# A change to a kernel

A Trainium2 kernel in Tile. Each change is traced through the code before it is run; then its result is given, and at the end why.

## The reference

~~~python
import math
import jax, jax.numpy as jnp
from jax import lax
import numpy as np
D_MODEL = 1024
BATCH = 1
SEQ = 512
DEPTH = 2
HEAD_DIM = 64
N_HEADS_DSWA = 8
DSWA_GROUPS = ((128, 1), (512, 4), (2048, 16))
N_HEADS_DIFF = 4
DIFF_VDIM = 2 * HEAD_DIM
WIDTH_DSWA = N_HEADS_DSWA * HEAD_DIM
WIDTH_DIFF = N_HEADS_DIFF * DIFF_VDIM
MIX_WIDTH = WIDTH_DSWA + WIDTH_DIFF
IN_SPLITS = (WIDTH_DSWA,) * 4 + (WIDTH_DIFF,) * 4
IN_COLS = sum(IN_SPLITS)
ROPE_THETA = 500000.0
ROPE_DIM = HEAD_DIM // 4
PLE_DIM = 256
Q_BLOCK = 128
RMS_EPS = 1e-6
SUBLN_EPS = 1e-5
kernel_name = "hymba_dswa_diffattn_ple"
def rmsnorm(x, g, eps=RMS_EPS):
    xf = x.astype(jnp.float32)
    y = xf * lax.rsqrt(jnp.mean(xf * xf, axis=-1, keepdims=True) + eps)
    return (y * g.astype(jnp.float32)).astype(x.dtype)
def rope_partial(x, pos):
    half = ROPE_DIM // 2
    inv = jnp.power(ROPE_THETA, -jnp.arange(half, dtype=jnp.float32) * (2.0 / ROPE_DIM))
    ang = pos.astype(jnp.float32)[:, None] * inv[None, :]
    cos, sin = jnp.cos(ang), jnp.sin(ang)
    xr = x[..., :ROPE_DIM].astype(jnp.float32)
    x1, x2 = xr[..., :half], xr[..., half:]
    rot = jnp.concatenate([x1 * cos - x2 * sin, x2 * cos + x1 * sin], axis=-1).astype(x.dtype)
    return jnp.concatenate([rot, x[..., ROPE_DIM:]], axis=-1)
def dilated_window_group(q, k, v, window, dilation):
    b, h, s, dh = q.shape
    w = window // dilation
    unit = w * dilation
    sp = -(-s // unit) * unit
    L = sp // dilation
    nb = L // w
    def to_blocks(t):
        t = jnp.pad(t, ((0, 0), (0, 0), (0, sp - s), (0, 0)))
        t = t.reshape(b, h, L, dilation, dh).swapaxes(2, 3)
        return t.reshape(b, h, dilation, nb, w, dh)
    def with_prev(t):
        prev = jnp.pad(t[:, :, :, :-1], ((0, 0), (0, 0), (0, 0), (1, 0), (0, 0), (0, 0)))
        return jnp.concatenate([prev, t], axis=4)
    qb = to_blocks(q)
    kc = with_prev(to_blocks(k))
    vc = with_prev(to_blocks(v))
    sc = jnp.einsum('bhrnqd,bhrnkd->bhrnqk', qb, kc).astype(jnp.float32) * (dh ** -0.5)
    i = jnp.arange(w)[:, None]
    j = jnp.arange(2 * w)[None, :]
    dist = w + i - j
    band = (dist >= 0) & (dist <= w)
    mask = band[None] & ((jnp.arange(nb)[:, None, None] > 0) | (j >= w)[None])
    sc = jnp.where(mask, sc, -jnp.inf)
    m = jnp.max(sc, axis=-1, keepdims=True)
    e = jnp.exp(sc - m)
    den = jnp.sum(e, axis=-1)
    o = jnp.einsum('bhrnqk,bhrnkd->bhrnqd', e, vc.astype(jnp.float32)) / den[..., None]
    lse = m[..., 0] + jnp.log(den)
    def from_blocks(t):
        rest = t.shape[5:]
        t = t.reshape((b, h, dilation, L) + rest).swapaxes(2, 3)
        return t.reshape((b, h, sp) + rest)[:, :, :s]
    return from_blocks(o), from_blocks(lse)
def dilated_attention(q, k, v):
    outs, lses = [], []
    for window, dilation in DSWA_GROUPS:
        o, lse = dilated_window_group(q, k, v, window, dilation)
        outs.append(o)
        lses.append(lse)
    wts = jax.nn.softmax(jnp.stack(lses, axis=0), axis=0)
    return jnp.sum(wts[..., None] * jnp.stack(outs, axis=0), axis=0).astype(q.dtype)
def diff_attention(q, k, v, lam, lambda_init, subln_gain):
    b, h, _, s, dh = q.shape
    nq = s // Q_BLOCK
    qb = q.reshape(b, h, 2, nq, Q_BLOCK, dh).transpose(3, 0, 1, 2, 4, 5)
    kpos = jnp.arange(s)
    def block(args):
        qblk, idx = args
        qpos = idx * Q_BLOCK + jnp.arange(Q_BLOCK)
        sc = jnp.einsum('bhcqd,bhckd->bhcqk', qblk, k).astype(jnp.float32) * (dh ** -0.5)
        causal = kpos[None, :] <= qpos[:, None]
        pr = jax.nn.softmax(jnp.where(causal, sc, -jnp.inf), axis=-1)
        a = pr[:, :, 0] - lam * pr[:, :, 1]
        return jnp.einsum('bhqk,bhkd->bhqd', a.astype(v.dtype), v)
    o = lax.map(block, (qb, jnp.arange(nq)))
    o = o.transpose(1, 2, 0, 3, 4).reshape(b, h, s, DIFF_VDIM)
    return rmsnorm(o, subln_gain, SUBLN_EPS) * (1.0 - lambda_init)
def hybrid_layer(h, p_i, layer_idx, norm_gain, w_in, w_out, lq1, lk1, lq2, lk2,
                 subln_gain, ple_norm_gain, w_ple_gate, w_ple):
    b, s, _ = h.shape
    pos = jnp.arange(s)
    u = rmsnorm(h, norm_gain) @ w_in
    qa, ka, va, ga, qd, kd, vd, gd = jnp.split(u, list(np.cumsum(IN_SPLITS)[:-1]), axis=-1)
    def heads_a(t):
        return t.reshape(b, s, N_HEADS_DSWA, HEAD_DIM).transpose(0, 2, 1, 3)
    qa_h = rope_partial(heads_a(qa), pos)
    ka_h = rope_partial(heads_a(ka), pos)
    oa = dilated_attention(qa_h, ka_h, heads_a(va))
    oa = oa.transpose(0, 2, 1, 3).reshape(b, s, WIDTH_DSWA)
    def heads_b(t):
        return t.reshape(b, s, N_HEADS_DIFF, 2, HEAD_DIM).transpose(0, 2, 3, 1, 4)
    qd_h = rope_partial(heads_b(qd), pos)
    kd_h = rope_partial(heads_b(kd), pos)
    vd_h = vd.reshape(b, s, N_HEADS_DIFF, DIFF_VDIM).transpose(0, 2, 1, 3)
    lambda_init = 0.8 - 0.6 * math.exp(-0.3 * layer_idx)
    lam = (jnp.exp(jnp.sum(lq1.astype(jnp.float32) * lk1.astype(jnp.float32)))
           - jnp.exp(jnp.sum(lq2.astype(jnp.float32) * lk2.astype(jnp.float32)))
           + lambda_init)
    od = diff_attention(qd_h, kd_h, vd_h, lam, lambda_init, subln_gain)
    od = od.transpose(0, 2, 1, 3).reshape(b, s, WIDTH_DIFF)
    y = jnp.concatenate([oa * jax.nn.silu(ga), od * jax.nn.silu(gd)], axis=-1) @ w_out
    h = h + y
    gate = jax.nn.sigmoid(rmsnorm(h, ple_norm_gain) @ w_ple_gate)
    return h + (p_i @ w_ple) * gate
def setup_inputs(seed: int = 0) -> dict:
    key = jax.random.key(seed)
    ks = jax.random.split(key, 16)
    f32 = jnp.float32
    nrm = lambda k, shape, scale: jax.random.normal(k, shape, f32) * scale
    return {
        "x": nrm(ks[0], (BATCH, SEQ, D_MODEL), 1.0),
        "p": nrm(ks[1], (DEPTH, BATCH, SEQ, PLE_DIM), 1.0),
        "attn_norm_gain": 1.0 + nrm(ks[2], (DEPTH, D_MODEL), 0.02),
        "w_in": nrm(ks[3], (DEPTH, D_MODEL, IN_COLS), D_MODEL ** -0.5),
        "w_out": nrm(ks[4], (DEPTH, MIX_WIDTH, D_MODEL), MIX_WIDTH ** -0.5),
        "lambda_q1": nrm(ks[5], (DEPTH, HEAD_DIM), 0.1),
        "lambda_k1": nrm(ks[6], (DEPTH, HEAD_DIM), 0.1),
        "lambda_q2": nrm(ks[7], (DEPTH, HEAD_DIM), 0.1),
        "lambda_k2": nrm(ks[8], (DEPTH, HEAD_DIM), 0.1),
        "subln_gain": 1.0 + nrm(ks[9], (DEPTH, DIFF_VDIM), 0.02),
        "ple_norm_gain": 1.0 + nrm(ks[10], (DEPTH, D_MODEL), 0.02),
        "w_ple_gate": nrm(ks[11], (DEPTH, D_MODEL, D_MODEL), D_MODEL ** -0.5),
        "w_ple": nrm(ks[12], (DEPTH, PLE_DIM, D_MODEL), 0.5 * PLE_DIM ** -0.5),
        "final_norm_gain": 1.0 + nrm(ks[13], (D_MODEL,), 0.02),
    }
def reference(x, p, attn_norm_gain, w_in, w_out, lambda_q1, lambda_k1, lambda_q2,
              lambda_k2, subln_gain, ple_norm_gain, w_ple_gate, w_ple, final_norm_gain):
    h = x
    for i in range(DEPTH):
        h = hybrid_layer(h, p[i], i, attn_norm_gain[i], w_in[i], w_out[i],
                         lambda_q1[i], lambda_k1[i], lambda_q2[i], lambda_k2[i],
                         subln_gain[i], ple_norm_gain[i], w_ple_gate[i], w_ple[i])
    return rmsnorm(h, final_norm_gain)
_drawn_inputs = setup_inputs
def setup_inputs(seed=0):
    import zlib
    import numpy as np
    out = dict(_drawn_inputs(seed))
    spreads = {}
    factors = {'attn_norm_gain': 3.275,
     'subln_gain': 6.817,
     'ple_norm_gain': 8.0,
     'final_norm_gain': 2.745}
    for name, (base, spread) in spreads.items():
        noise = np.random.default_rng([zlib.crc32(name.encode()), seed]).standard_normal(out[name].shape)
        drawn = base * np.exp(spread * noise) if base else spread * noise
        out[name] = __import__('jax').numpy.asarray(drawn.astype(out[name].dtype))
    for name, factor in factors.items():
        out[name] = (out[name] * factor).astype(out[name].dtype)
    return out
~~~

## The kernel

This version passes the check below. Parts that the changes do not touch are left out, as marked.

~~~python
import bisect
import math
import numpy as np
import concourse.bass as bass
from concourse import mybir
from concourse.masks import make_identity
F32 = mybir.dt.float32
F32R = mybir.dt.float32r
AF = mybir.ActivationFunctionType
OP = mybir.AluOpType
PSUM = bass.MemoryType.PSUM
DRAM = bass.MemoryType.DRAM
D = 1024
S = 512
DEPTH = 2
HD = 64
PLE = 256
T = S // 128
KB = D // 128
ROPE_THETA = 500000.0
ROPE_DIM = 16
NEG = -1.0e30
EPS = 1e-6
SUB_EPS = 1e-5
QOFF = [0, 128, 384, 768]
UNITS = 48
def const_tables():
# ... lines 28 to 42 left out
    mult = (((dist >= 0) & (dist <= 128)).astype(np.int64) + ((dist >= 0) & (dist % 4 == 0))
            + ((dist >= 0) & (dist % 16 == 0)))
    ma = np.where(mult > 0, 8.0 * np.log(np.maximum(mult, 1)), NEG).astype(np.float32)
    md = np.where(dist >= 0, 0.0, NEG).astype(np.float32)
    return np.ascontiguousarray(np.stack([c, s, ma, md], axis=1))
class Plan:
    def __init__(self):
        self.pieces, self.items = [], []
    def pe(self, t, us, f, *a):
        self.pieces.append((t, len(self.pieces), us, f, a))
    def at(self, t, us, f, *a):
        self.items.append((t, us, f, a))
    def run(self, machine):
        clock, places, times, todo = 0.0, [], [], []
        for t, n, us, f, a in sorted(self.pieces, key=lambda x: x[:2]):
            todo.append((clock, 0, n, f, a))
            places.append(t)
            clock += us
            times.append(clock)
        for n, (t, us, f, a) in enumerate(self.items):
            i = bisect.bisect_right(places, t)
            todo.append(((times[i - 1] if i else 6.0 * t) + us, 1, n, f, a))
        for _, _, _, f, a in sorted(todo, key=lambda x: x[:3]):
            machine.call += 1
            f(*a)
class Machine:
    def __init__(self, nc):
        self.log, self.call = [], 0
        self.eng = {"PE": nc.tensor, "ACT": nc.scalar, "DVE": nc.vector, "POOL": nc.gpsimd, "SP": nc.sync}
    def proxy(self, e):
        return Proxy(self, e)
    @staticmethod
    def region(ap):
# ... lines 76 to 89 left out
        runs = [off]
        for st, n in free[:-1]:
            if st:
                runs = [r + st * i for r in runs for i in range(n)]
        n = free[-1][1] if free[-1][0] else 1
        m = 0
        for r in runs:
            m |= ((1 << n) - 1) << r
        return (p0 // 32, (p0 + np_ + 31) // 32), m
    def add(self, e, op, args, kw):
        outs = [args[0]] + ([kw["accum_out"]] if kw.get("accum_out") is not None else [])
        ins = [a for a in list(args[1:]) + [v for k, v in kw.items() if k != "accum_out"]
               if hasattr(a, "ap") and hasattr(a, "offset")]
        self.log.append((e, op, args, kw, outs, ins, self.call))
    @staticmethod
    def cost(e, op, args, kw):
# ... lines 106 to 109 left out
        aps = [a for a in args[1:] if hasattr(a, "ap")]
        acc = kw.get("accum_out") is not None
        if e == "PE":
            if op == "transpose":
# ... lines 114 to 117 left out
        if e == "ACT":
            by_row = any(hasattr(kw.get(k), "ap") for k in ("scale", "bias"))
            t = 0.18 + 0.00084 * n + (0.19 if acc else 0.0) + (0.1 if by_row else 0.0)
        elif e == "DVE":
            two = sum(a.space != PSUM and a.free_size() == n for a in aps) >= 2
# ... lines 123 to 128 left out
            else:
                t = 0.15 + 0.00106 * n + (0.08 if acc else 0.0)
        else:
            t = 0.6 if n <= 1 else 1.0 if n <= 8 else 0.1 + 0.0026 * n
        return t, t + 0.08
    def accesses(self, x):
        e, op, args, kw, outs, ins, call = x
        todo = []
        for aps, w in ((ins, False), (outs, True)):
            for a in aps:
                if a.space == DRAM and not a.name.startswith("hsave"):
# ... lines 140 to 150 left out
        if e == "PE":
            todo.append(((outs[0].name, "sums"), 1, True))
        return todo
    def schedule(self):
# ... lines 155 to 164 left out
        N = len(nodes)
# ... lines 166 to 173 left out
        for i, n in enumerate(nodes):
            dep = set()
            for j in n:
                todo = self.accesses(log[j])
                for k, m, w in todo:
                    for p, mp, wp in seen.get(k, ()):
                        if (w or wp) and mp & m:
                            dep.add(p)
                for k, m, w in todo:
                    lst = seen.setdefault(k, [])
# ... lines 184 to 198 left out
        def lag(i):
            c = done[i]
            return c[0] + 2.0 + c[1] / 200e3 if isinstance(c, tuple) else c
# ... lines 202 to 233 left out
                landed.append(fin)
            else:
                fin = t + done[i]
            for s in succ[i]:
                if eng[s] == "PE":
                    r = t + busy[i] if e == "PE" else fin + MARGIN
                else:
                    r = fin
                ready_at[s] = max(ready_at[s], r)
                left[s] -= 1
                if not left[s]:
                    waiting[eng[s]].append(s)
        self.model = (max(free.values()), order, nodes, eng, busy, preds)
        return [j for _, _, i in order for j in nodes[i]]
    def replay(self):
        for i in self.schedule():
            e, op, args, kw = self.log[i][:4]
            getattr(self.eng[e], op)(*args, **kw)
class Proxy:
    def __init__(self, machine, e):
        self.machine, self.e = machine, e
    def __getattr__(self, op):
        def call(*args, **kw):
            self.machine.add(self.e, op, args, kw)
        return call
START = 8.0
MARGIN = 1.5
SEQ = ["vd", "d0", "d1", "va", "a0", "a1", "gd", "ga", "o0", "o1", "p0", "p1"]
QD = [7.6, 8.6, 9.6, 10.6, 11.6, 12.6, 13.6, 14.6]
QA = [19.6, 20.6, 21.6, 22.6, 23.6, 24.6, 25.6, 26.6]
LT, LP, LO = 1.5, 2.15, 1.3
PASSES = ((0, 0), (0, 1), (1, 0))
TO = [0, 512, 896, 1152]
def trunk(tc, x, p, w_in, w_out, w_gate, w_ple, final_gain, tables, xt, gt, lams, sub, out):
    nc = tc.nc
    x2 = x.rearrange("b s d -> (b s) d")
    out2 = out.rearrange("b s d -> (b s) d")
    M = Machine(nc)
    ACT, DVE, POOL, SPQ, PE = (M.proxy(e) for e in ("ACT", "DVE", "POOL", "SP", "PE"))
    mm = PE.matmul
    with tc.tile_pool(name="sb", bufs=1) as sb, tc.tile_pool(name="ps", bufs=1, space=PSUM) as psp, \
            tc.tile_pool(name="dr", bufs=1, space=DRAM) as drp:
        XY = [sb.tile([128, 16 * 512], F32R, name=f"xy{i}") for i in range(2)]
        NPAIR = 5
        RING = sb.tile([128, NPAIR, 2, 2, 512], F32R, name="ring")
        NSTG = 3
        STG = sb.tile([128, NSTG, 2, 512], F32, name="stg")
        QK = sb.tile([128, 2, 6, 512], F32R, name="qk")
        NT = sb.tile([128, 3, 512], F32R, name="nt")
        FR = sb.tile([128, 12 * 512], F32, name="fr")
        PT = sb.tile([128, 2, 1280], F32R, name="pt")
        OF = sb.tile([128, 8, 512], F32, name="of")
        MISC = sb.tile([128, 3, 512], F32, name="misc")
        CT = sb.tile([128, 4, 512], F32, name="ct")
        CR = sb.tile([128, 3, 512], F32, name="cr")
        GT = sb.tile([128, DEPTH * 2 * KB], F32, name="gt")
        IDT = sb.tile([128, 128], F32, name="idt")
        ST = sb.tile([128, 192], F32, name="st")
        hsave = drp.tile([D, S], F32, name="hsave")
        BANK = [psp.tile([128, 512], F32, name=f"b{i}") for i in range(8)]
        C, SN, MA, MD = (CT[:, i, :] for i in range(4))
        NHALF = ST[:, 0:4]
        LAM = [ST[:, 4 + l:5 + l] for l in range(DEPTH)]
        GSUB = [ST[:, 8 + l:9 + l] for l in range(DEPTH)]
        SS = ST[:, 16:32]
        RS = ST[:, 32:36]
        RS0 = ST[:, 136:140]
        VAR = ST[:, 36:40]
        RF = ST[:, 140:144]
        DST = ST[:, 40:56]
        HST = ST[:, 64:128]
        C0, SN0, RB = (CR[:, i, :] for i in range(3))
        FRB = FR.rearrange("p (b n) -> p b n", n=512)
        def HC(kb):
            return FRB[:, kb, :]
        def H(t, h):
            return FRB[:, t + 8 * (1 - h), :]
        XN = H
        SQ = [FRB[:, 8 + i, :] for i in range(2)]
        ACC = FRB[:, 10, :]
        PB = [FR[:, 1280 * i:1280 * (i + 1)] for i in range(3)]
        RT = [[FR[:, 3840 + 1024 * i + 512 * j:3840 + 1024 * i + 512 * (j + 1)] for j in range(2)]
              for i in range(2)]
        def UT(reg, lo, kb):
            return XY[reg][:, (8 * lo + kb) * 512:(8 * lo + kb + 1) * 512]
        def VD(reg, j):
            return XY[reg][:, j * 1024:(j + 1) * 1024].rearrange("p (h s d) -> p h s d", h=4, s=2)
        def VA(reg, j):
            return XY[reg][:, 4096 + j * 1024:4096 + (j + 1) * 1024].rearrange(
                "p (h s d) -> p h s d", h=8, s=2)
        GN = [OF[:, 2 * i:2 * i + 2, :].rearrange("p a n -> p (a n)") for i in range(2)]
        PTF = OF[:, 4:6, :]
        TH = [OF[:, 6 + i, :] for i in range(2)]
        GP = [OF[:, 2 + i, :] for i in range(2)]
        PLT = [PT[:, i, 0:1024].rearrange("p (k n) -> p k n", k=2) for i in range(2)]
# ... lines 329 to 331 left out
        NWARM = 14
        def bank():
            nbank[0] += 1
            return BANK[2 + (nbank[0] - 1) % 6]
        def move(dst, src):
            SPQ.dma_start(dst.bitcast(F32), src.bitcast(F32))
        loads = []
        def add_pair(t, us, src, hi, lo, eng):
            loads.append((t, us, src, hi, lo, eng))
        def stage(n):
            return OF[:, 4:6, :] if n == NSTG else STG[:, (n - (n > NSTG)) % NSTG]
        def emit_loads():
            order = sorted(range(len(loads)), key=lambda i: loads[i][:2])
            for n, i in enumerate(order):
                t, us, src, hi, lo, eng = loads[i]
                st = stage(n)
                def load(st=st, src=src):
                    SPQ.dma_start(st, src)
                def high(st=st, hi=hi):
                    ACT.activation(hi, st, AF.Copy)
                def low(k, st=st, hi=hi, lo=lo, eng=eng):
                    eng[k].tensor_sub(lo[:, k], st[:, k], hi[:, k])
                if n <= NSTG:
                    at(-10, 54.05 + 0.1 * n, load)
# ... lines 356 to 362 left out
        def chunk(s0, src, k0=0):
            slots = {}
            for r in range(4):
# ... lines 366 to 369 left out
                if s0 == 0:
                    t, us = -10, 62.0 + 0.05 * r
                    eng = [DVE, POOL]
                else:
                    t, us = (s0 - 1.5, 0.0) if r == 0 else (s0 - 1 + 0.25 * r, 0.1)
                    eng = [POOL, POOL] if r < 3 else [DVE, POOL]
                add_pair(t, us, src[row], RING[:, slot, 0], RING[:, slot, 1], eng)
            def w(lo, kb):
                return RING[:, slots[kb // 2], lo, kb % 2, :]
            return w
        nunit = [0]
        def unit(s, w, ureg, kind, idx, done, k0=0, cols=slice(0, 512), length=1.0):
            o = BANK[nunit[0] % 2][:, cols]
            nunit[0] += 1
            def part(i):
                kb = (i + k0) % KB
                for n, (ul, wl) in enumerate(PASSES):
                    if kind == "tok":
                        a, b = UT(ureg, ul, kb)[:, idx * 128:(idx + 1) * 128], w(wl, kb)[:, cols]
                    else:
                        a, b = w(wl, kb)[:, idx * 128:(idx + 1) * 128], UT(ureg, ul, kb)
                    mm(o, a, b, start=(i == 0 and n == 0), stop=(i == KB - 1 and n == 2))
            for i in range(KB):
                pe(s + length * i / 8, 0.648 * length, part, i)
            done(s + 0.99 * length, o)
        def units_by_rows(s0, w, ureg, dones):
            o = [BANK[0], BANK[1], bank(), bank()]
            def part(r, t):
                for kb in (2 * r, 2 * r + 1):
                    for n, (ul, wl) in enumerate(PASSES):
                        mm(o[t], UT(ureg, ul, kb)[:, t * 128:(t + 1) * 128], w(wl, kb),
                           start=(kb == 0 and n == 0), stop=(kb == KB - 1 and n == 2))
            for r in range(4):
                for t in range(T):
                    pe(s0 + r + 0.25 * t, 1.362, part, r, t)
            for t in range(T):
                dones[t](s0 + 3.2 + 0.25 * t, o[t])
        def split(kb, reg, g):
            gain = GT[:, g * KB + kb:g * KB + kb + 1]
            ACT.activation(UT(reg, 0, kb), HC(kb), AF.Copy, scale=gain)
            DVE.scalar_tensor_tensor(UT(reg, 1, kb), HC(kb), gain, UT(reg, 0, kb), op0=OP.mult, op1=OP.subtract)
        def squares(kb):
            to = SQ[kb % 2] if kb else ACC
            ACT.activation(to, HC(kb), AF.Square)
            if kb:
                POOL.tensor_add(ACC, ACC, to)
        def factors(tt, scale):
            b = {}
            def tr():
                b[0] = bank()
                for t in range(T):
                    PE.transpose(b[0][:, t * 128:(t + 1) * 128], ACC[:, t * 128:(t + 1) * 128], IDT)
            def f():
                DVE.tensor_reduce(VAR, b[0].rearrange("p (t n) -> p t n", n=128), axis=mybir.AxisListType.X, op=OP.add)
                DVE.tensor_scalar(VAR, VAR, scale / D, scale * EPS, op0=OP.mult, op1=OP.add)
                POOL.tensor_tensor(RS, VAR, NHALF, op=OP.pow)
            pe(tt, 0.436, tr)
            at(tt, 0.1, f)
        def spread(tt, rs, rot):
            b = {}
            def tr():
                b[0] = bank()
                for t in range(T):
                    PE.transpose(b[0][:, t * 128:(t + 1) * 128], rs[:, t:t + 1].to_broadcast([128, 128]), IDT)
            def f():
                ACT.activation(RB, b[0], AF.Copy)
                if rot:
                    DVE.tensor_mul(C0, C, b[0])
                    DVE.tensor_mul(SN0, SN, b[0])
            pe(tt, 0.436, tr)
            at(tt, 0.1, f)
        def sumsq(t, h):
            ACT.activation(GP[h], H(t, h), AF.Square, scale=1.0 / 32, accum_out=SS[:, 2 * t + h:2 * t + h + 1])
        def rstd(t, to=RS):
            DVE.tensor_scalar(VAR[:, t:t + 1], SS[:, 2 * t:2 * t + 1], SS[:, 2 * t + 1:2 * t + 2],
                              EPS, op0=OP.add, op1=OP.add)
            POOL.tensor_tensor(to[:, t:t + 1], VAR[:, t:t + 1], NHALF[:, 0:1], op=OP.pow)
        def xn(t, h, gain):
            DVE.scalar_tensor_tensor(XN(t, h), H(t, h), RF[:, t:t + 1],
                                     gain[:, 512 * h:512 * (h + 1)], op0=OP.mult, op1=OP.mult)
        def load_gain(i, src):
            SPQ.dma_start(GN[i], src.partition_broadcast(128))
        def setup():
            DVE.memset(PT[:, 0, 0:512].bitcast(F32), 0.0)
            DVE.memset(NHALF, -0.5)
            for i in range(2):
                for e in range(2):
                    POOL.memset(QK[64 - 64 * e:128 - 64 * e, i, 4 + e].bitcast(F32), 0.0)
            ACT.activation(ST[:, 132:136], NHALF, AF.Exp)
            make_identity(nc, IDT)
        def load_gt():
            SPQ.dma_start(GT, gt)
        def load_xt(r):
            SPQ.dma_start(FRB[:, 2 * r:2 * r + 2, :], xt[:, 2 * r:2 * r + 2, :])
        def xt_hi(kb):
            ACT.activation(UT(0, 0, kb), FRB[:, kb, :], AF.Copy, scale=GT[:, kb:kb + 1])
        def xt_lo(kb):
            DVE.scalar_tensor_tensor(UT(0, 1, kb), FRB[:, kb, :], GT[:, kb:kb + 1], UT(0, 0, kb),
                                     op0=OP.mult, op1=OP.subtract)
        X0 = [FR[:, 4096:5120], FR[:, 5120:6144], GN[0], GN[1]]
        def load_x(t):
            SPQ.dma_start(X0[t], x2[t * 128:(t + 1) * 128, :])
        def x_sumsq(t, h):
            v = X0[t][:, 512 * h:512 * h + 512]
            acc = SS[:, 2 * t + h:2 * t + h + 1]
            if h:
                ACT.activation(v, v, AF.Square, scale=1.0 / 32, accum_out=acc)
            else:
                DVE.tensor_tensor_reduce(v, v, v, scale=1.0 / D, scalar=0.0, op0=OP.mult, op1=OP.add,
                                         accum_out=acc)
        def warm_up():
            b = bank()
            for i in range(NWARM):
                mm(b, PT[:, 0, 0:128], PT[:, 0, 0:512], start=(i == 0), stop=(i == NWARM - 1))
        def load_tables(i):
            SPQ.dma_start(CT[:, 2 * i:2 * i + 2, :], tables[:, 2 * i:2 * i + 2, :])
        LR = MISC[:, 0, :].rearrange("p (l a d) -> p l a d", l=DEPTH, a=4)
        def load_lambdas():
            SPQ.dma_start(MISC[:, 0, :], lams.partition_broadcast(128))
            SPQ.dma_start(ST[:, 8:8 + DEPTH], sub)
        def lambdas():
            tmp = ST[:, 128:132]
            prod = MISC[:, 2, 0:256].rearrange("p (l c d) -> p l c d", l=DEPTH, c=2)
            DVE.tensor_mul(prod, LR[:, :, 0::2, :], LR[:, :, 1::2, :])
            DVE.tensor_reduce(tmp, MISC[:, 2, 0:256].rearrange("p (c d) -> p c d", d=HD),
                              axis=mybir.AxisListType.X, op=OP.add)
            ACT.activation(tmp, tmp, AF.Exp)
            for l in range(DEPTH):
                li = 0.8 - 0.6 * math.exp(-0.3 * l)
                DVE.scalar_tensor_tensor(LAM[l], tmp[:, 2 * l + 1:2 * l + 2], -li,
                                         tmp[:, 2 * l:2 * l + 1], op0=OP.add, op1=OP.subtract)
                DVE.tensor_scalar(GSUB[l], GSUB[l], 0.5 * (1.0 - li), None, op0=OP.mult)
        def st(us, f, *a):
            at(-10, 60 + us, f, *a)
        st(-9, setup)
        st(-8.5, load_gt)
        for r in range(4):
            st(-6 + 0.1 * r, load_xt, r)
        at(0, 0.5, load_tables, 0)
        at(0, 0.6, load_tables, 1)
        at(0, 0.7, load_lambdas)
        at(3.5, 0, lambdas)
        pe(-3, 6.0, warm_up)
        for kb in range(KB):
            st(2.0 + 0.1 * kb, xt_hi, kb)
            st(2.05 + 0.1 * kb, xt_lo, kb)
        for t in range(T):
            st(3.0 + 0.3 * t, load_x, t)
            for h in range(2):
                st(3.1 + 0.3 * t, x_sumsq, t, h)
            st(3.2 + 0.3 * t, rstd, t, RS0)
        spread(2.5, RS0, True)
        nP = [0]
        nst = [0]
        def softmax_rows(b, pr, e, mask):
            r = {}
            buf = QK[:, pr % 2]
            q, k1, k2 = buf[:, e], buf[:, 2 + e], buf[:, 4 + e]
            def qk(i):
                if i == 0:
                    r["P"] = PB[nP[0] % 3]
                    nP[0] += 1
                    s = HST[:, 16 * (nst[0] % 4):16 * (nst[0] % 4) + 16]
                    nst[0] += 1
                    r["m"], r["d"], r["r"] = (s[:, 4 * j:4 * j + 4] for j in range(3))
                if i in (0, 2, 3):
                    r["b"] = bank()
                o = r["b"][:, 128:384] if i == 1 else r["b"][:, 0:(i + 1) * 128]
                r[i] = o
                n = (i + 1) * 128
                mm(o, q[:, i * 128:(i + 1) * 128], k1[:, 0:n], start=True, stop=False)
                mm(o, q[:, i * 128:(i + 1) * 128], k2[:, 0:n], start=False, stop=True)
            def pq(i):
                return r["P"][:, QOFF[i]:QOFF[i] + (i + 1) * 128]
            def mx(i):
                DVE.tensor_tensor_reduce(pq(i), r[i], mask[:, 512 - (i + 1) * 128:], scale=-0.125,
                                         scalar=3.0e38, op0=OP.add, op1=OP.min,
                                         accum_out=r["m"][:, i:i + 1])
            def ex(i):
                ACT.activation(pq(i), pq(i), AF.Exp, bias=r["m"][:, i:i + 1], scale=-1.0,
                               accum_out=r["d"][:, i:i + 1])
            def rec():
                DVE.reciprocal(r["r"], r["d"])
            r["rec"] = rec
            for i in range(4):
                pe(b + (0.0, 0.01, 0.13, 0.26)[i], (0.11, 0.22, 0.33, 0.43)[i], qk, i)
                at(b + (0.01, 0.01, 0.13, 0.26)[i], 0.1 + 0.05 * i, mx, i)
                at(b + 0.26, (0.3, 0.7, 1.2, 1.8)[i], ex, i)
            r["pq"] = pq
            return r
        def transposed(tb, r):
            bk = {}
            W, O = [512, 384, 384], [0, 512, 896]
            def tr(g):
                bk[g] = bank()
                c = 0
                for j in ((0,), (1,), (2, 3))[g]:
                    for i in range(j, 4):
                        PE.transpose(bk[g][:, c:c + 128], r["pq"](i)[:, j * 128:(j + 1) * 128], IDT)
                        c += 128
            def hi(g):
                ACT.activation(PT[:, 0, O[g]:O[g] + W[g]], bk[g][:, :W[g]], AF.Copy)
            def lo(g):
                DVE.tensor_sub(PT[:, 1, O[g]:O[g] + W[g]], bk[g][:, :W[g]], PT[:, 0, O[g]:O[g] + W[g]])
# ... lines 574 to 577 left out
        def head_a(l, B, pr, e, vreg):
            b = B + QA[2 * pr + e]
            r = softmax_rows(b, pr, e, MA)
            def norm(i):
                ACT.activation(r["pq"](i), r["pq"](i), AF.Copy, scale=r["r"][:, i:i + 1])
            at(b + 0.26, 2.6, r["rec"])
            for i in range(4):
# ... lines 585 to 587 left out
            def pv(j):
                if j == 0:
                    o[0] = bank()
                v = VA(vreg, j)[:, 2 * pr + e].rearrange("p s d -> p (s d)")
                for lo in range(2):
                    mm(o[0][:, j * 128:], v, PT[:, lo, TO[j]:TO[j] + 512 - j * 128],
                       start=(j == 0 and lo == 0), stop=(j == 3 and lo == 1))
            def ev1():
                ACT.activation(MISC[0:64, e, :], o[0][64:128, :], AF.Copy, scale=0.5)
            def ev2():
                DVE.scalar_tensor_tensor(OF[64 * e:64 * e + 64, pr, :], o[0][0:64, :], 0.5, MISC[0:64, e, :],
                                         op0=OP.mult, op1=OP.add)
            for j in range(4):
                pe(b + LP + 0.05 * j, (0.432, 0.324, 0.216, 0.216)[j], pv, j)
            at(b + LP + 0.15, 0.1, ev1)
            at(b + LP + 0.15, 0.65, ev2)
        def head_d(l, B, pr, vreg):
# ... lines 605 to 607 left out
            def lam():
                r2["rec"]()
                DVE.scalar_tensor_tensor(r2["r"], r1["d"], LAM[l], r2["r"], op0=OP.mult, op1=OP.mult)
                DVE.scalar_tensor_tensor(r1["r"], r1["d"], SUB_EPS, r1["d"], op0=OP.mult, op1=OP.mult)
            def comb(i):
                DVE.scalar_tensor_tensor(r1["pq"](i), r2["pq"](i), r2["r"][:, i:i + 1], r1["pq"](i),
                                         op0=OP.mult, op1=OP.add)
            at(b + 0.26, 2.6, lam)
            for i in range(4):
# ... lines 617 to 619 left out
            def pv(i):
                if i % 2 == 0:
                    o[i // 2] = bank()
                ob = o[i // 2][:, (i % 2) * 256:(i % 2) * 256 + 256]
                for j in range(i + 1):
                    v = VD(vreg, j)[:, pr].rearrange("p s d -> p (s d)")
                    for lo in range(2):
                        c = TO[j] + (i - j) * 128
                        mm(ob, PT[:, lo, c:c + 128], v, start=(j == 0 and lo == 0),
                           stop=(j == i and lo == 1))
# ... lines 630 to 632 left out
            def half(g, s):
                return o[g].rearrange("p (i s d) -> p i s d", i=2, s=2)[:, :, s, :]
            def ev1(g):
                ACT.activation(tmp[:, 2 * g:2 * g + 2, :], half(g, 1), AF.Copy)
            def ev2(g):
                DVE.tensor_add(ot[:, 2 * g:2 * g + 2, :], half(g, 0), tmp[:, 2 * g:2 * g + 2, :])
            def sq(i):
                ACT.activation(jk, ot[:, i, :], AF.Square, accum_out=DST[:, i:i + 1])
            def rs():
                DVE.scalar_tensor_tensor(DST[:, 4:8], DST[:, 0:4], 1.0 / 128, r1["r"], op0=OP.mult, op1=OP.add)
                POOL.tensor_tensor(DST[:, 8:12], DST[:, 4:8], NHALF, op=OP.pow)
            def sc():
                DVE.tensor_mul(ot, ot, DST[:, 8:12].unsqueeze(2).to_broadcast([128, 4, 128]))
            def tr():
                o[2] = bank()
                for i in range(4):
                    PE.transpose(o[2][:, i * 128:(i + 1) * 128], ot[:, i, :], IDT)
            def ev3():
                ACT.activation(OF[:, 4 + pr, :], o[2], AF.Copy, scale=GSUB[l])
            for i in range(4):
                pe(b + LP + 0.07 * i, 0.218 * (i + 1), pv, i)
# ... lines 654 to 663 left out
        SHUF = list(range(8, 16)) + list(range(8)) + list(range(16, 32))
        nrt = [0]
        def qk_done(pr, isk):
            def done(t, o):
                r = {}
                buf = QK[:, pr % 2]
                def rot1():
                    r[0] = RT[nrt[0] % 2]
                    nrt[0] += 1
                    DVE.stream_shuffle(r[0][1], o, SHUF)
                    DVE.tensor_mul(r[0][0], o, C0)
                def rot2():
                    POOL.tensor_mul(r[0][1], r[0][1], SN0)
                    POOL.tensor_add(r[0][0], r[0][0], r[0][1])
                def hi():
                    ACT.activation(NT[:, 2 * isk], r[0][0], AF.Copy)
                def lo():
                    if not isk:
                        DVE.tensor_sub(NT[:, 1], r[0][0], NT[:, 0])
                        return
                    for e in range(2):
                        a = slice(64 * e, 64 * e + 64)
                        DVE.tensor_sub(buf[a, 4 + e], r[0][0][a], NT[a, 2])
                def place_hi():
                    for e in range(2):
                        src = NT[64 * e:64 * e + 64, 2 * isk]
                        move(buf[64 * e:64 * e + 64, 2 * isk + e], src)
                        if isk:
                            move(buf[64 - 64 * e:128 - 64 * e, 2 + e], src)
                def place_lo():
                    for e in range(2):
                        move(buf[64 - 64 * e:128 - 64 * e, e], NT[64 * e:64 * e + 64, 1])
# ... lines 696 to 703 left out
        def v_done(view, nh, rs):
            def done(t, o):
                src = o.rearrange("p (h d) -> p h d", h=nh)
                def hi():
                    ACT.activation(view[:, :, 0, :], src, AF.Copy, scale=rs)
                def lo():
                    DVE.scalar_tensor_tensor(view[:, :, 1, :], src, rs, view[:, :, 0, :],
                                             op0=OP.mult, op1=OP.subtract)
                at(t, 0.05, hi)
                at(t, 0.6, lo)
            return done
        def gate_done(kb, ureg, lo_from):
            def done(t, o):
                sg = MISC[:, 2, :]
                def f():
                    g = RT[1][kb % 2]
                    DVE.tensor_mul(g, o, RB)
                    ACT.activation(sg, g, AF.Tanh, scale=0.5)
                    DVE.scalar_tensor_tensor(sg, sg, 1.0, g, op0=OP.add, op1=OP.mult)
                def g():
                    DVE.tensor_mul(OF[:, kb, :], OF[:, kb, :], sg)
                def hi():
                    ACT.activation(UT(ureg, 0, kb), OF[:, kb, :], AF.Copy)
                def lo():
                    DVE.tensor_sub(UT(ureg, 1, kb), OF[:, kb, :], UT(ureg, 0, kb))
# ... lines 729 to 733 left out
        def wout_done(kb, reg, g):
            def done(s, o):
                def add():
                    DVE.tensor_add(HC(kb), HC(kb), o)
                at(s, 0.05, add)
                at(s, 0.7, split, kb, reg, g)
                at(s, 1.3, squares, kb)
            return done
        def ple_c_done(kb, r, reg, g):
            def done(s, o):
                th, gp = TH[kb % 2], GP[kb % 2]
                def f():
                    DVE.tensor_mul(gp, o, RB)
                    ACT.activation(th, gp, AF.Tanh, scale=0.5)
                    DVE.scalar_tensor_tensor(th, th, 1.0, r[0], op0=OP.add, op1=OP.mult)
                def add():
                    DVE.tensor_add(HC(kb), HC(kb), th)
                def save():
                    SPQ.dma_start(hsave[kb * 128:(kb + 1) * 128, :], HC(kb))
                at(s, 0.05, f)
                at(s, 1.3, add)
                at(s, 2.0, split, kb, reg, g)
                at(s, 2.6, squares, kb)
                at(s, 2.7, save)
            return done
        def ple_done(t, h, r, ht, cols=slice(0, 512)):
            def done(s, o):
                th = TH[t % 2][:, cols]
                hh = H(t, h)[:, cols]
                def f():
                    ACT.activation(th, o, AF.Tanh, scale=RS[:, t:t + 1])
                    DVE.scalar_tensor_tensor(th, th, 1.0, r[0][:, cols], op0=OP.add, op1=OP.mult)
                def g():
                    DVE.tensor_add(hh, ht[0][:, cols], th)
                at(s, 0.05, f)
                at(s, 1.3, g)
                if cols == slice(0, 512):
                    at(s, 1.9, sumsq, t, h)
            return done
        def last_norm(s):
            a, b = slice(0, 256), slice(256, 512)
            acc = [SS[:, 8 + i:9 + i] for i in range(3)]
            t = T - 1
            def first():
                DVE.tensor_scalar(acc[0], SS[:, 2 * t:2 * t + 1], EPS, None, op0=OP.add)
            def half_sumsq(i):
                c = (a, b)[i]
                DVE.tensor_tensor_reduce(TH[t % 2][:, c], H(t, 1)[:, c], H(t, 1)[:, c], scale=1.0 / D,
                                         scalar=acc[i], op0=OP.mult, op1=OP.add, accum_out=acc[i + 1])
            def gained():
                POOL.tensor_mul(XN(t, 0), H(t, 0), GN[0][:, 0:512])
                POOL.tensor_mul(XN(t, 1)[:, a], H(t, 1)[:, a], GN[0][:, 512:768])
            def scale():
                POOL.tensor_tensor(RF[:, t:t + 1], acc[2], NHALF[:, 0:1], op=OP.pow)
            def finish():
                rows = slice(t * 128, (t + 1) * 128)
                DVE.tensor_scalar(XN(t, 1)[:, a], XN(t, 1)[:, a], RF[:, t:t + 1], None, op0=OP.mult)
                SPQ.dma_start(out2[rows, 512:768], XN(t, 1)[:, a])
                ACT.activation(XN(t, 0), XN(t, 0), AF.Copy, scale=RF[:, t:t + 1])
                ACT.dma_start(out2[rows, 0:512], XN(t, 0))
                DVE.scalar_tensor_tensor(XN(t, 1)[:, b], H(t, 1)[:, b], RF[:, t:t + 1], GN[0][:, 768:1024],
                                         op0=OP.mult, op1=OP.mult)
                SPQ.dma_start(out2[rows, 768:1024], XN(t, 1)[:, b])
            at(s, 0.1, first)
            at(s + 0.495, 1.8, half_sumsq, 0)
            at(s + 0.495, 1.9, gained)
            at(s + 0.99, 1.8, half_sumsq, 1)
            at(s + 0.99, 1.9, scale)
            at(s + 0.99, 2.0, finish)
        for l in range(DEPTH):
            B = UNITS * l
            X, Y = l % 2, 1 - l % 2
            wi = w_in[l]
            at_of = {name: B + 4 * i for i, name in enumerate(SEQ)}
            def qk_chunk(name, g):
                s0 = at_of[name]
                w = chunk(s0, wi[CHUNK[name]])
                for n, c in enumerate((0, 2, 1, 3)):
                    unit(s0 + n, w, X, "col", c, qk_done(2 * g + n // 2, n % 2))
            def v_chunk(name, view, nh):
                s0 = at_of[name]
                w = chunk(s0, wi[CHUNK[name]])
                dones = [v_done(view(Y, t), nh, (RS if l else RS0)[:, t:t + 1]) for t in range(T)]
                if name == SEQ[0]:
                    units_by_rows(s0, w, X, dones)
                    return
                for t in range(T):
                    unit(s0 + t, w, X, "tok", t, dones[t])
            def g_chunk(name, kb0):
                s0 = at_of[name]
                w = chunk(s0, wi[CHUNK[name]])
                for i in range(4):
                    unit(s0 + i, w, X, "col", i, gate_done(kb0 + i, Y, B + QA[7] + LP + 0.2))
            def o_chunk(name, h):
                s0 = at_of[name]
                w = chunk(s0, w_out[l, h], 4)
                for c in range(4):
                    unit(s0 + c, w, Y, "col", c, wout_done(4 * h + c, X, 2 * l + 1), 4)
                if h:
                    factors(s0 + 4.45, 4.0 if l else 1.0)
                    if l == 0:
                        spread(s0 + 4.8, RS, False)
            def p_chunk(name, h):
                s0 = at_of[name]
                w = chunk(s0, w_gate[l, h])
                for t in range(T):
                    r, ht = {}, {}
                    def ple_mm(t=t, r=r, l=l):
                        r[0] = bank()
                        n = 0
                        tt = slice(t * 128, (t + 1) * 128)
                        for kb in range(2):
                            for ul, wl in PASSES:
                                if l == 0:
                                    a, b = QK[:, h, 2 * wl + kb, tt], PLT[ul][:, kb, :]
                                else:
                                    a, b = PLT[ul][:, kb, tt], QK[:, h, 2 * wl + kb, :]
                                mm(r[0], a, b, start=(n == 0), stop=(n == 5))
                                n += 1
                    def h_tr(t=t, ht=ht):
                        ht[0] = bank()
                        for k in range(4):
                            PE.transpose(ht[0][:, k * 128:(k + 1) * 128],
                                         HC(4 * h + k)[:, t * 128:(t + 1) * 128], IDT)
# ... lines 858 to 870 left out
                    if h:
                        def fin(t=t):
                            rstd(t, RF)
                            for k in range(2):
                                xn(t, k, GN[0])
                                SPQ.dma_start(out2[t * 128:(t + 1) * 128, 512 * k:512 * k + 512], XN(t, k))
                        at(e, 2.6, fin)
                if h and l + 1 < DEPTH:
                    factors(s0 + 5.4, 1.0)
                    spread(s0 + 6.3, RS, True)
            for name in SEQ:
                if name == "vd":
# ... lines 883 to 892 left out
                    g_chunk(name, 0)
                elif name[0] == "o":
                    o_chunk(name, int(name[1]))
                else:
                    p_chunk(name, int(name[1]))
            for pr in range(4):
                head_d(l, B, pr, Y)
                for e in range(2):
                    head_a(l, B, pr, e, Y)
            def reload(t, l=l):
                SPQ.dma_start(FRB[:, 2 * t:2 * t + 2, :], xt[:, 2 * t:2 * t + 2, :] if l == 0 else
                              hsave[256 * t:256 * t + 256].rearrange("(b p) n -> p b n", p=128))
            for t in range(T):
                at(B + 29.6 + 0.1 * t, 0, reload, t)
            def load_p(l=l):
                SPQ.dma_start(PTF, p[l])
            def p_hi(kb):
                ACT.activation(PLT[0][:, kb, :], PTF[:, kb, :], AF.Copy, scale=0.5)
            def p_lo(kb):
                DVE.scalar_tensor_tensor(PLT[1][:, kb, :], PTF[:, kb, :], 0.5, PLT[0][:, kb, :],
                                         op0=OP.mult, op1=OP.subtract)
            at(B + 33.0, 0, load_p)
            for kb in range(2):
                at(B + 35.3 + 0.3 * kb, 0.1, p_hi, kb)
                at(B + 35.3 + 0.3 * kb, 0.65, p_lo, kb)
            if l + 1 == DEPTH:
                at(B + 33.2, 0, load_gain, 0, final_gain)
            for h in range(2):
                add_pair(B + 36.4 + 2 * h, 0, w_ple[l, h, 0], QK[:, h, 0:2], QK[:, h, 2:4], [POOL, POOL])
        emit_loads()
        with tc.manual_schedule():
            plan.run(M)
            M.replay()
_INS = ["x", "p", "w_in", "w_out", "w_ple_gate", "w_ple", "final_norm_gain"]
def layout(name, a):
    a = np.asarray(a)
    if name == "p":
        a = a[:, 0].transpose(0, 2, 1).reshape(DEPTH, 2, 128, S).transpose(0, 2, 1, 3)
    elif name in ("w_in", "w_out", "w_ple_gate", "w_ple"):
        if name == "w_in":
            qa, ka, va, ga, qd, kd, vd, gd = np.split(a, 8, axis=2)
            cols = [c[:, :, 256 * g:256 * g + 256] for q, k in ((qa, ka), (qd, kd)) for g in range(2) for c in (q, k)]
            a = np.concatenate(cols + [va, ga, vd, gd], axis=2)
        d, k, n = a.shape
        a = a.reshape(d, k // 256, 2, 128, n // 512, 512).transpose(0, 4, 1, 3, 2, 5)
    return np.ascontiguousarray(a)
CHUNK = {"a0": 0, "a1": 1, "d0": 2, "d1": 3, "va": 4, "ga": 5, "vd": 6, "gd": 7}
def kernel(**inputs):
    import concourse.bacc as _bacc
    import concourse.tile as _tile
    from concourse.bass_utils import run_bass_kernel_spmd as _run
    nc = _bacc.Bacc("TRN2", target_bir_lowering=False, num_devices=1, dynamic_dma_scratch_size=1024)
    arrays, args = {}, []
    for name in _INS + ["tables", "xt", "gt", "lams", "sub"]:
        if name == "xt":
            a = np.ascontiguousarray(np.asarray(inputs["x"])[0].T.reshape(KB, 128, S).transpose(1, 0, 2))
        elif name == "gt":
            a = np.stack([np.asarray(inputs[v]) for v in ("attn_norm_gain", "ple_norm_gain")], axis=1)
            a = np.ascontiguousarray(a.reshape(DEPTH * 2 * KB, 128).T)
        elif name == "lams":
            a = np.ascontiguousarray(np.stack([np.asarray(inputs[f"lambda_{v}"]) for v in ("q1", "k1", "q2", "k2")],
                                              axis=1).reshape(DEPTH * 4 * HD))
        elif name == "sub":
            a = np.ascontiguousarray(np.asarray(inputs["subln_gain"]).T)
        else:
            a = const_tables() if name == "tables" else layout(name, inputs[name])
        arrays[f"in_{name}_dram"] = a
        args.append(nc.dram_tensor(f"in_{name}_dram", a.shape, mybir.dt.from_np(a.dtype),
                                   kind="ExternalInput").ap())
    args.append(nc.dram_tensor("out_0_dram", (1, S, D), F32, kind="ExternalOutput").ap())
    with _tile.TileContext(nc) as tc:
        trunk(tc, *args)
    r = _run(nc, [arrays], core_ids=[0])
    return r.results[0]["out_0_dram"]
~~~

## The check

Each version is built for the chip and then run in the instruction-level simulator with its race detector on. The run must end, and the outputs must be finite and agree with the reference within bounds. A version can fail by a data race, a semaphore race, a deadlock, NaN or inf, wrong values, a read of memory that it has not written, or a refusal by the build. The simulator fills memory that was never written with NaN and refuses most reads of bytes that still belong to an earlier tile. Tile gives a tile its slot at its first write; tiles of one tag take their slots in the order in which the code first writes them, while other ready work may be reordered; a deadlock over slots is found when the kernel is built.

## Change 1, to the kernel above

~~~diff
--- before.py
+++ after.py
@@ -264,9 +264,8 @@
 LT, LP, LO = 1.5, 2.15, 1.3
 PASSES = ((0, 0), (0, 1), (1, 0))
 TO = [0, 512, 896, 1152]
-def trunk(tc, x, p, w_in, w_out, w_gate, w_ple, final_gain, tables, xt, gt, lams, sub, out):
+def trunk(tc, p, w_in, w_out, w_gate, w_ple, final_gain, tables, xt, gt, lams, sub, out):
     nc = tc.nc
-    x2 = x.rearrange("b s d -> (b s) d")
     out2 = out.rearrange("b s d -> (b s) d")
     M = Machine(nc)
     ACT, DVE, POOL, SPQ, PE = (M.proxy(e) for e in ("ACT", "DVE", "POOL", "SP", "PE"))
@@ -413,7 +412,7 @@
             ACT.activation(to, HC(kb), AF.Square)
             if kb:
                 POOL.tensor_add(ACC, ACC, to)
-        def factors(tt, scale):
+        def factors(tt, scale, to=RS):
             b = {}
             def tr():
                 b[0] = bank()
@@ -422,7 +421,7 @@
             def f():
                 DVE.tensor_reduce(VAR, b[0].rearrange("p (t n) -> p t n", n=128), axis=mybir.AxisListType.X, op=OP.add)
                 DVE.tensor_scalar(VAR, VAR, scale / D, scale * EPS, op0=OP.mult, op1=OP.add)
-                POOL.tensor_tensor(RS, VAR, NHALF, op=OP.pow)
+                POOL.tensor_tensor(to, VAR, NHALF, op=OP.pow)
             pe(tt, 0.436, tr)
             at(tt, 0.1, f)
         def spread(tt, rs, rot):
@@ -466,19 +465,8 @@
         def xt_lo(kb):
             DVE.scalar_tensor_tensor(UT(0, 1, kb), FRB[:, kb, :], GT[:, kb:kb + 1], UT(0, 0, kb),
                                      op0=OP.mult, op1=OP.subtract)
-        X0 = [FR[:, 4096:5120], FR[:, 5120:6144], GN[0], GN[1]]
-        def load_x(t):
-            SPQ.dma_start(X0[t], x2[t * 128:(t + 1) * 128, :])
-        def x_sumsq(t, h):
-            v = X0[t][:, 512 * h:512 * h + 512]
-            acc = SS[:, 2 * t + h:2 * t + h + 1]
-            if h:
-                ACT.activation(v, v, AF.Square, scale=1.0 / 32, accum_out=acc)
-            else:
-                DVE.tensor_tensor_reduce(v, v, v, scale=1.0 / D, scalar=0.0, op0=OP.mult, op1=OP.add,
-                                         accum_out=acc)
         def warm_up():
-            b = bank()
+            b = BANK[7]
             for i in range(NWARM):
                 mm(b, PT[:, 0, 0:128], PT[:, 0, 0:512], start=(i == 0), stop=(i == NWARM - 1))
         def load_tables(i):
@@ -513,12 +501,10 @@
         for kb in range(KB):
             st(2.0 + 0.1 * kb, xt_hi, kb)
             st(2.05 + 0.1 * kb, xt_lo, kb)
-        for t in range(T):
-            st(3.0 + 0.3 * t, load_x, t)
-            for h in range(2):
-                st(3.1 + 0.3 * t, x_sumsq, t, h)
-            st(3.2 + 0.3 * t, rstd, t, RS0)
-        spread(2.5, RS0, True)
+        for kb in range(KB):
+            st(4.0 + 0.5 * kb, squares, kb)
+        factors(2.8, 1.0, RS0)
+        spread(3.0, RS0, True)
         nP = [0]
         nst = [0]
         def softmax_rows(b, pr, e, mask):
@@ -923,7 +909,7 @@
         with tc.manual_schedule():
             plan.run(M)
             M.replay()
-_INS = ["x", "p", "w_in", "w_out", "w_ple_gate", "w_ple", "final_norm_gain"]
+_INS = ["p", "w_in", "w_out", "w_ple_gate", "w_ple", "final_norm_gain"]
 def layout(name, a):
     a = np.asarray(a)
     if name == "p":
~~~

### Trace

1. The diff, hunk by hunk.
   - `trunk` loses its argument `x` and the view `x2`.
   - `factors` gains `to=RS`, the target of its `pow`.
   - `X0`, `load_x` and `x_sumsq` go. They used FR columns 4096:6144, GN and SS.
   - `warm_up` takes `BANK[7]` instead of `bank()`.
   - The four rounds of load, sum of squares and `rstd(t, RS0)` go. In their place come `squares(kb)` for eight blocks, `factors(2.8, 1.0, RS0)`, and `spread` moved from 2.5 to 3.0.
   - `_INS` loses "x".

2. Arguments. `_INS` now gives p, w_in, w_out, w_ple_gate, w_ple and final_norm_gain. Then come tables, xt, gt, lams, sub and the output. The new signature lists the same twelve in that order. The "xt" branch still reads `inputs["x"]` directly, so no array is lost. This closes.

3. Arithmetic of the new sums. `HC(kb)` is `FRB[:, kb, :]`, where `load_xt` puts the raw transposed x. `xt_hi` writes to `UT(0, 0, kb)` and leaves FRB alone, so the gain is not in the squares. For kb=0 the Square goes to ACC (block 10). For kb=1 it goes to SQ[1] (block 9) and for kb=7 to block 9 again, each added to ACC by POOL. After kb=7, ACC[p, token] holds eight terms. Four 128×128 transposes put tokens on partitions, and the reduce over 128 columns gives the whole sum over 1024 features. With scale 1.0, VAR is sum/1024 + 1e-6, and the power of -0.5 is the wanted factor. The values are right if the order is right.

4. Legality and neighbours. `POOL.tensor_tensor(to, VAR, NHALF, op=OP.pow)` has three SBUF operands of [128, 4], and RS0 is `ST[:, 136:140]`. No PSUM is touched by POOL, which the Trainium skill forbids. Blocks 8 to 10 held x before, which is no longer loaded. RT (columns 3840:5888) overlaps them, but its first use comes from qk units at time 4 and later, logged after `squares`. This closes.

5. Banks. `units_by_rows` calls `bank()` twice while planning, giving BANK[2] and BANK[3]. At run time `warm_up` previously took BANK[4] and `spread` took BANK[5]. Now `warm_up` is on 7, and `factors` and `spread` take 4 and 5. These differ from 0 to 3, which the vd units hold open. The `start=True` of the warm-up clears only its own bank, since the Trainium skill limits that clearing to the one 2 KiB bank. This closes.

6. Who writes RS0 before its first read? The removed `rstd(t, RS0)` were placed by `st` at 3.2 to 4.1, long before `spread`. Now the only writer is the `f` of `factors`. The log order is set by `Plan.run`, so the clock has to be worked out.
   - `pe(-3, 6.0, warm_up)`: called at 0, clock becomes 6.0.
   - vd pieces at `s0 + r + 0.25 * t`, 1.362 each, with s0 = 0: 0, 0.25, …, 2.75 are twelve pieces. The first is called at 6.0, the seventh (1.5) at 14.172, the twelfth (2.75) at 20.982. The clock becomes 22.344.
   - `tr` of `factors` at 2.8: called at 22.344, clock becomes 22.78.
   - Next piece: two have t = 3.0, the `tr` of `spread` and the vd piece r=3, t=0 (exactly 0+3+0). `sorted(self.pieces, key=lambda x: x[:2])` breaks the tie by registration number. `spread` is registered before the `for l in range(DEPTH)` loop, so it comes first and is called at 22.78.
   - `f` of `factors`: `at(tt, 0.1, f)` finds times[i-1] = 22.78 and runs at 22.88.

7. Question: does 22.88 really come after the reading call? `todo` is sorted by (clock, kind, n): (22.78, 0, …) precedes (22.88, 1, …). So the log receives `PE.transpose(..., rs[:, t:t + 1].to_broadcast([128, 128]), IDT)` with rs = RS0 before `POOL.tensor_tensor(to, VAR, NHALF, op=OP.pow)` writes RS0. No printed piece lies between 2.8 and 3.0 that would push `spread` back. The layer's other calls have gaps: `factors(s0 + 4.45)` and `spread(s0 + 4.8)` have pieces at 4.5, 4.625 and 4.75 of 0.648 each between them.

8. Could the later machinery repair the order? The printed part of `schedule` walks the log and adds a dependency of a later entry on an earlier overlapping one when either writes. The transpose is the earlier entry, so the write waits for the read, never the reverse. `replay` issues that order. Parts of `schedule` and `accesses` are left out, but the printed loop fixes the direction.

9. Were columns 136:140 of ST written by anything else? `setup` writes ST 0:4 and 132:136. `load_lambdas` writes 8:10. `lambdas` uses 128:132, plus LAM at 4:6. SS is 16:32, RS 32:36, VAR 36:40, RF 140:144, HST 64:128. No printed line writes 136:140. They are unwritten memory at the time of the four transposes, for all four columns.

10. Consequence. RB, C0 and SN0 come from that bank, so the rotations of q and k in layer 0 would carry the fill value. `v_done` at 3.2 and later takes RS0 after `f` at 22.88, so the v path is sound. The squares, called at 4.0 to 7.5, do precede the `factors` transposes at 22.344.

11. Weighing. The arithmetic, banks and arguments hold. The one fault is certain on every schedule, since it is in the logged program order: `spread` reads RS0 before its only writer. Because dependencies respect that order, it is no race. The forecast is a read of never-written memory, met at the first transpose of RS0; the same fault would otherwise show as NaN in C0, SN0 and RB.

Verdict before the run: it reads memory that it has not written, or goes out of bounds (chance of passing: 5 in 100).

### Result

The version produced NaN or inf.

~~~text
NonfiniteError: b7_86 has 65536 nan elements, 100%
~~~

## Trying a fix

Steps 6 to 9 found it. `b7_86` names `BANK[7]`, and 65536 is 128 times 512, the whole bank that `spread` fills. Both layers plan `units_by_rows`, so its bank is likely 7 rather than step 5's 5. The `spread` call must follow the `pow`.

~~~diff
--- before.py
+++ after.py
@@ -505,5 +505,5 @@
             st(4.0 + 0.5 * kb, squares, kb)
         factors(2.8, 1.0, RS0)
-        spread(3.0, RS0, True)
+        spread(3.2, RS0, True)
         nP = [0]
         nst = [0]
~~~

At 3.2 the vd piece of 3.0 comes first: it is called at 22.78 and moves the clock to 24.142. The `pow` is called at 22.88, so RS0 is logged before its transposes. C0 and SN0 follow at 24.678, before the first q and k rotation, and the order of `bank()` calls is unchanged. What remains is a second fault hidden by the NaN, perhaps in left-out scheduling lines; that risk looks small. Chance of passing: 90 in 100.

The patched version passed the check.

The run confirms that calling `spread` behind the `pow` removes the NaN and that no second fault was hidden; the patched version was not run on a chip. The patch cures the fault and gives up nothing of the change. By the same count, moving `factors` to 2.6 instead would also serve, since the vd piece at 2.75 would then stand between (not run). The message itself names bank 7; that the count gives this bank to `spread` rests on the left-out start of `nbank`.

## Why change 1 failed

The deciding rule comes from the code: `Plan.run` logs calls by computed clock, and `schedule` makes a later entry wait for an earlier one that overlaps it when either writes, never the reverse. So `spread` has to be called after the 0.1 that `at(tt, 0.1, f)` adds. Before the change, `rstd(t, RS0)` was logged at 3.2 to 4.1, well ahead of any `spread`.

A chip would be harmed too: the code's order makes the tables come from stale SBUF bytes (not run).

The trace in hindsight. The forecast was right about the fault; the result reports it as NaN, the other outcome step 11 allowed, and meets it already in the bank from which C0, SN0 and RB are made. Steps 6 and 7 decided it: 22.78 against 22.88.

Step 5 miscounts the banks. It says that `bank()` is called twice while planning, that "`factors` and `spread` take 4 and 5", and earlier that `warm_up` was on BANK[4] and `spread` on BANK[5]. `units_by_rows` is planned in both layers, so `bank()` is called four times while planning, giving 2 to 5 if `nbank` starts at 0 (that line is left out). The run then starts at 6: formerly `warm_up` 6 and `spread` 7, now `factors` 6 and `spread` 7, which agrees with the bank in the message. The step's conclusion holds with these numbers, since neither 6 nor 7 is among the banks 0 to 3 of the vd units.

Step 7's comparison with pieces at 4.5 to 4.75 rested on `p_chunk`, which is partly left out. The pass of the patched version, which moves only `spread`, bears out that RS0 was unwritten at the read.

To carry over. When a planner orders calls by a computed clock, recompute the call times for each moved writer and reader, including ties and small offsets such as 0.1, and confirm the write is logged first.
